# A change to a kernel

A Trainium2 kernel in raw Bass. Each change is traced through the code before it is run; then its result is given, and at the end why.

## The inputs

From the reference program:

~~~python
D_MODEL = 2048
BATCH = 1
SEQ = 512
DEPTH = 1
DEC_BATCH = 8
DEC_SEQ = 4
PAST_LEN = 4096
PAGE_SIZE = 128
MIX_A = D_MODEL // 2
MIX_B = D_MODEL - MIX_A
GDN_HEADS = 8
GDN_DK = MIX_A // GDN_HEADS
GDN_DV = MIX_A // GDN_HEADS
QK_W = GDN_HEADS * GDN_DK
QKV_W = 2 * QK_W + GDN_HEADS * GDN_DV
CONV_W = 4
CHUNK = 64
POOL_WINDOWS = (2, 4, 8, 16)
POOL_GROUPS = len(POOL_WINDOWS)
POOL_CH = MIX_B // POOL_GROUPS
POOL_BUF = max(POOL_WINDOWS) - 1
N_MEM = 256
X_HEADS = 4
X_HEAD_DIM = D_MODEL // X_HEADS
EPS = 1e-6
COL_ZA = QKV_W
COL_A = COL_ZA + GDN_HEADS * GDN_DV
COL_B = COL_A + GDN_HEADS
COL_U = COL_B + GDN_HEADS
COL_ZB = COL_U + MIX_B
IN_COLS = COL_ZB + MIX_B
kernel_name = "hymba_gdn_pool_memxattn_step"
_drawn_inputs = setup_inputs
def setup_inputs(seed: int = 0) -> dict:
    key = jax.random.key(seed)
    ks = jax.random.split(key, 26)
    f32 = jnp.float32
    n_l = DEPTH
    def nrm(k, shape, scale):
        return jax.random.normal(k, shape, f32) * scale
    def gain(k, shape):
        return 1.0 + 0.02 * jax.random.normal(k, shape, f32)
    dt = jnp.exp(jax.random.uniform(ks[11], (n_l, GDN_HEADS), f32, math.log(1e-3), math.log(1e-1)))
    dt_bias = dt + jnp.log(-jnp.expm1(-dt))
    a_log = jnp.log(jax.random.uniform(ks[12], (n_l, GDN_HEADS), f32, 1.0, 16.0))
    return {
        "x_prompt": nrm(ks[0], (BATCH, SEQ, D_MODEL), 1.0),
        "x_sample": nrm(ks[1], (DEC_BATCH, DEC_SEQ, D_MODEL), 1.0),
        "mem_prompt": nrm(ks[2], (BATCH, N_MEM, D_MODEL), 1.0),
        "cache_mem_k": nrm(ks[3], (n_l, DEC_BATCH, N_MEM, X_HEADS, X_HEAD_DIM), 1.0),
        "cache_mem_v": nrm(ks[4], (n_l, DEC_BATCH, N_MEM, X_HEADS, X_HEAD_DIM), 1.0),
        "state_delta": nrm(ks[5], (n_l, DEC_BATCH, GDN_HEADS, GDN_DK, GDN_DV), 0.1),
        "state_conv": nrm(ks[6], (n_l, DEC_BATCH, CONV_W - 1, QKV_W), 1.0),
        "state_pool": nrm(ks[7], (n_l, DEC_BATCH, POOL_BUF, MIX_B), 1.0),
        "norm_mix": gain(ks[8], (n_l, D_MODEL)),
        "w_in": nrm(ks[9], (n_l, D_MODEL, IN_COLS), D_MODEL ** -0.5),
        "conv_w": nrm(ks[10], (n_l, CONV_W, QKV_W), CONV_W ** -0.5),
        "a_log": a_log,
        "dt_bias": dt_bias,
        "gdn_norm": gain(ks[13], (n_l, GDN_DV)),
        "pool_w": nrm(ks[14], (n_l, POOL_GROUPS, POOL_CH, POOL_CH), POOL_CH ** -0.5),
        "pool_scale": gain(ks[15], (n_l, MIX_B)),
        "w_out": nrm(ks[16], (n_l, D_MODEL, D_MODEL), D_MODEL ** -0.5),
        "norm_mem": gain(ks[17], (n_l, D_MODEL)),
        "norm_cross": gain(ks[18], (n_l, D_MODEL)),
        "w_cq": nrm(ks[19], (n_l, D_MODEL, D_MODEL), D_MODEL ** -0.5),
        "w_ck": nrm(ks[20], (n_l, D_MODEL, D_MODEL), D_MODEL ** -0.5),
        "w_cv": nrm(ks[21], (n_l, D_MODEL, D_MODEL), D_MODEL ** -0.5),
        "w_co": nrm(ks[22], (n_l, D_MODEL, D_MODEL), D_MODEL ** -0.5),
        "norm_final": gain(ks[23], (D_MODEL,)),
    }
def setup_inputs(seed=0):
    import zlib
    import numpy as np
    out = dict(_drawn_inputs(seed))
    spreads = {}
    factors = {'gdn_norm': 7.543,
     'pool_scale': 8.0,
     'norm_mem': 2.824,
     'norm_cross': 8.0,
     'norm_final': 2.868}
    for name, (base, spread) in spreads.items():
        noise = np.random.default_rng([zlib.crc32(name.encode()), seed]).standard_normal(out[name].shape)
        drawn = base * np.exp(spread * noise) if base else spread * noise
        out[name] = jnp.asarray(drawn.astype(out[name].dtype))
    for name, factor in factors.items():
        out[name] = (out[name] * factor).astype(out[name].dtype)
    return out
~~~

## The kernel

This version passes the check below. Parts that the changes do not touch are left out, as marked.

~~~python
from contextlib import ExitStack
from dataclasses import dataclass
import numpy as np
import concourse.bass as bass
from concourse import mybir
F32 = mybir.dt.float32
F32R = mybir.dt.float32r
ALU = mybir.AluOpType
ACT = mybir.ActivationFunctionType
AX_X = mybir.AxisListType.X
P = 128
D = 2048
KT = D // P
SEQ = 512
NB, NT = 8, 4
NS = NB * NT
TOK = SEQ + NS
# ... lines 18 to 26 left out
COL_U = COL_A + 2 * HEADS
COL_ZB = COL_U + MIX
WINDOWS = (2, 4, 8, 16)
NG = 4
BUF = 15
EPS = 1e-6
# ... lines 33 to 39 stand in the diff
CSEG = 3 + NT
EXTN = 3 + SEQ + NB * CSEG
YN = EXTN - 3
USEG = BUF + NT
UN = BUF + SEQ + NB * USEG
NTILE = 116
# ... lines 46 to 49 left out
C_SUB = C_UP + T32
C_BLK, C_E16 = C_SUB + P, C_SUB + 2 * P
C_SINCL = C_E16 + BLK
# ... lines 53 to 55 left out
NCONST = C_INV + NG * 16
C_REQ = NCONST
NCONST_ALL = C_REQ + NB * NS
G_MIX, G_MEM, G_CROSS, G_FINAL, G_GDN, G_POOL = 0, 16, 32, 48, 64, 65
NGAIN = 73
NCONV = 4 * NQKV
def constants():
# ... lines 63 to 68 left out
    c[:, C_OWN:C_OWN + T32] = j % T32 // BLK == x // BLK
    c[:, C_UP:C_UP + T32] = (j % T32 < BLK) & (x >= BLK)
    c[:, C_SUB:C_SUB + P] = -1.0 * ((i // BLK == j // BLK) & (i > j))
    c[:, C_BLK:C_BLK + P] = i // BLK == j // BLK
    c[:, C_E16:C_E16 + BLK] = j % BLK == np.arange(BLK)[None, :]
# ... lines 74 to 88 left out
        self.sem, self.left_at = sem, left_at
# ... lines 90 to 94 left out
def build(nc, t):
    with ExitStack() as ctx:
        ARENA, ARENA_END = 16512, 229344
        def sem(name):
            return ctx.enter_context(nc.semaphore(name))
        def put(name, shape, dtype, at):
            return nc.alloc_sbuf_tensor_at(name, [P] + list(shape), dtype, offset=ARENA + 4 * at)
        def area(start, end):
            pos = [start]
            def take(name, shape, dtype=F32):
                n = int(np.prod(shape))
                o = put(name, shape, dtype, pos[0])
                pos[0] += -(-n // 8) * 8
                assert pos[0] <= end, (name, pos[0], end)
                return o
            take.pos = pos
# ... lines 111 to 126 left out
        cst = keep("cst", [NCONST])
# ... lines 128 to 131 left out
        M_W = keep.pos[0]
# ... lines 133 to 135 left out
        ident = cst[:, C_ID:C_ID + P]
        ones = cst[:, C_ONE:C_ONE + P]
        eps_col = cst[:, C_EPS:C_EPS + 1]
        pj = ctx.enter_context(nc.psum_tensor("pj", [P, 4, 512], F32))
        dk = ctx.enter_context(nc.psum_tensor("dk", [P, 4, 512], F32))
# ... lines 141 to 197 left out
        def split_low(dve, stage, j, q):
# ... lines 199 to 204 left out
            dve.tensor_tensor(lo[q][:], w[q][:], high_of(n, q)[:].bitcast(F32), ALU.subtract).then_inc(lo_split, 1)
# ... lines 206 to 235 left out
        take = area(M_W, M_END - 576)
# ... lines 237 to 256 left out
        MEM_PARTS = ((0, 0), (0, 1), (1, 0), (1, 1), (0, 2), (1, 2), (0, 3), (1, 3))
# ... lines 258 to 262 left out
        def x_stats(act, n, src, rows):
# ... lines 264 to 276 left out
            act.activation(stat[0:rows, o + 1:o + 2], stat[0:rows, o:o + 1], ACT.Sqrt, scale=1.0 / D,
# ... lines 278 to 282 left out
        def x_turn(pe, src, drained, slot, part, rows):
            at_least(pe, x_bank, drained)
            for m in range(4):
                k = 4 * part + m
# ... lines 287 to 289 left out
        def x_take_high(act, c, slot, part, dst, lo, rows, g0):
            act.wait_ge(x_turned, c + 1)
            for m in range(4):
                k = 4 * part + m
                a = act.activation(dst[:, k, bass.ds(lo, rows)], dk[:, slot % 3, m * rows:(m + 1) * rows], ACT.Copy,
                                   scale=gain[:, g0 + k:g0 + k + 1])
            a.then_inc(x_high, 1)
        def x_take_low(dve, nhigh, slot, part, hi, dst, lo, rows, g0):
            dve.wait_ge(x_high, nhigh + 1)
            for m in range(4):
                k = 4 * part + m
                a = dve.scalar_tensor_tensor(dst[:, k, bass.ds(lo, rows)], dk[:, slot % 3, m * rows:(m + 1) * rows],
                                             gain[:, g0 + k:g0 + k + 1], hi[:, k, bass.ds(lo, rows)].bitcast(F32),
                                             ALU.mult, ALU.subtract)
# ... lines 304 to 309 left out
        def x_cols_high(act, j, b, rows):
            act.wait_ge(x_scaled, scaled_before(j) + 2 + b)
            for k in range(4 * b, 4 * b + 4):
                a = act.activation(a_hi[:, k, j * P - P:j * P - P + rows], xs_cols[:, k, 0:rows], ACT.Copy,
                                   scale=gain[:, G_MIX + k:G_MIX + k + 1])
            a.then_inc(x_high, 1)
        def x_cols_low(dve, j, b, rows):
# ... lines 317 to 319 left out
            for k in range(4 * b, 4 * b + 4):
                a = dve.scalar_tensor_tensor(a_lo[:, k, at], xs_cols[:, k, 0:rows], gain[:, G_MIX + k:G_MIX + k + 1],
                                             a_hi[:, k, at].bitcast(F32), ALU.mult, ALU.subtract)
            a.then_inc(x_bank, 1)
        def pool_mem(pool):
            for j in range(1, 6):
# ... lines 326 to 329 left out
                for b in range(4):
                    pool.tensor_tensor(xs_cols[:, 4 * b:4 * b + 4, 0:rows], xts[:, 4 * b:4 * b + 4, 0:rows],
                                       rbc[:, 0:rows].unsqueeze(1).to_broadcast([P, 4, rows]), ALU.mult).then_inc(x_scaled, 1)
        def x_block(j):
            return NS if j == 5 else P
        def sp_mem(sp):
            sp.dma_start(xin[0][:], t["mem_prompt"][0, 0:P, :]).then_inc(x_loaded, 16)
            sp.dma_start(cst[:, 0:NFIRST], t["consts"][:, 0:NFIRST]).then_inc(const_loaded, 16)
            for q in range(3):
# ... lines 339 to 341 left out
                if q == 1:
                    sp.dma_start(cst[:, NFIRST:NCONST], t["consts"][:, NFIRST:NCONST]).then_inc(ab_loaded, 16)
# ... lines 344 to 425 left out
        def pe_mem(pe):
# ... lines 427 to 434 left out
            def turn_mem(c):
                def step(pe):
                    block, part = MEM_PARTS[c]
# ... lines 438 to 441 left out
                    x_turn(pe, xin[block], c - 2, c, part, P)
# ... lines 443 to 484 left out
        def take_natural(eng, g, m):
# ... lines 486 to 492 left out
            a = eng.tensor_scalar(o, i, over, None, ALU.mult) if m else eng.activation(o, i, ACT.Copy, scale=over)
            a.then_inc(pj_read, 2)
        def act_mem(act):
# ... lines 496 to 503 left out
            def take_mem(c):
                block, part = MEM_PARTS[c]
                x_take_high(act, c, c, part, hm_hi, block * P, P, G_MEM)
# ... lines 507 to 533 left out
        def dve_mem(dve):
# ... lines 535 to 543 left out
            def take_mem(c):
                block, part = MEM_PARTS[c]
                x_take_low(dve, c, c, part, hm_hi, hm_lo, block * P, P, G_MEM)
# ... lines 547 to 593 left out
        hc = low_area("hc", [4, 5])
        comp = low_area("comp", [CH + 1, BLK])
        xs = low_area("xs", [CH + 1, BLK])
        xt = low_area("xt", [CH + 1, BLK])
        take = area(M_DELTA, M_ROWS)
# ... lines 599 to 607 left out
        u32 = take("u32", [CH, T32])
        uu = take("uu", [CH, P])
        fold = take("fold", [CH, P])
        take("sq_end", [2 * TOK - CH * P])
        t32 = put("t32", [CH, T32], F32, take.pos[0] - 2 * TOK)
        s32 = put("s32", [CH, T32], F32, take.pos[0] - 2 * TOK + CH * T32)
# ... lines 614 to 626 stand in the diff
        sqo_high = put("sqo_high", [TOK], F32R, vbk_at)
        sqo_low = put("sqo_low", [TOK], F32R, vbk_at + TOK)
        sq_split = Reused(x_high, high_before(6))
        take = area(M_B + 10 * TOK, M_B + 16 * TOK)
        s0 = take("s0", [NB, P])
        zraw = take("zraw", [TOK])
# ... lines 633 to 636 left out
        kds = take("kds", [P])
# ... lines 638 to 643 left out
        kd = vbk[:, SEQ:2 * SEQ].rearrange("p (c n) -> p c n", c=CH)
        ds_, dbs, lts, us, ats, rt, tmp, qs_, os_ = (smp[:, i, :] for i in range(9))
        incl = cst[:, C_INCL:C_INCL + P]
        by_block = lambda x: x.rearrange("p (a i) -> p a i", i=BLK)
        S_ = slice(0, NS)
        S2 = slice(0, 2 * NS)
        def per_chunk(x):
            return x.unsqueeze(1).to_broadcast([P, CH, P])
# ... lines 652 to 655 left out
        (qk_silu, vz_silu, sq_done, ssq_done, ln_done, rn_done, d_ready, d_exp, eg_ready, kq_normed, qg_ready,
         dmi_ready, db_ready, kk_done, at_ready, lt_ready, u_ready, kd_ready, v_turned, vb_ready) = (
            sem(n) for n in (
                "qk_silu", "vz_silu", "sq_done", "ssq_done", "ln_done", "rn_done", "d_ready", "d_exp", "eg_ready",
                "kq_normed", "qg_ready", "dmi_ready", "db_ready", "kk_done", "at_ready", "lt_ready",
                "u_ready", "kd_ready", "v_turned", "vb_ready"))
        tt_done, t_next = sem("tt_done"), sem("t_next")
        t0_done, t_ready, ltm_ready, p1_done, p1_ready, tu_done, u_next = (
            sem(n) for n in ("t0_done", "t_ready", "ltm_ready", "p1_done", "p1_ready", "tu_done", "u_next"))
        masked, comp_ready, own_ready, rep_done, sub_step = (
# ... lines 666 to 671 stand in the diff
        (ks_done, r_ready, vn_done, vn_ready, so_done, s_ready, s_stored, ksq_done, qs_ready, rt_step, rt_ready,
         rt_turned, rs_ready, vns_done, vns_ready, vx_ready, os_done, os_ready, s0_scaled, sup_done, s0_new,
         s0_stored) = (sem(n) for n in (
            "ks_done", "r_ready", "vn_done", "vn_ready", "so_done", "s_ready", "s_stored", "ksq_done", "qs_ready",
            "rt_step", "rt_ready", "rt_turned", "rs_ready", "vns_done", "vns_ready", "vx_ready", "os_done", "os_ready",
# ... lines 677 to 683 left out
        take = area(M_W + 4096, M_W + 8192)
# ... lines 685 to 688 left out
        take = area(M_B, M_B + 10 * TOK)
# ... lines 690 to 708 left out
        def pool_rows(pool):
            pool.wait_ge(x_bank, banked_before(6))
            pool.wait_ge(vec_turned, 3)
            pool.memset(comp[:], 0.0)
# ... lines 713 to 726 left out
        def act_rows(act, q):
# ... lines 728 to 732 left out
            if q == 0:
# ... lines 734 to 736 left out
                step(act.activation(head_col[H_, 3:4], head_col[H_, 2:3], ACT.Copy, scale=-1.0))
            if q == 1:
# ... lines 739 to 742 left out
                step(act.activation(r_e[H_, :], r_e[H_, :], ACT.Exp, scale=-1.0))
# ... lines 744 to 750 left out
        def dve_rows(dve, q):
# ... lines 752 to 755 left out
            if q == 0:
                dve.wait_ge(ab_high, 1)
                dve.tensor_tensor(ab[:, :, AB_LOW], ab_f[:], ab[:, :, AB_HIGH].bitcast(F32), ALU.subtract).then_inc(ab_low, 1)
# ... lines 759 to 775 left out
            if q == "sums":
# ... lines 777 to 792 left out
                dve.tensor_tensor(b, a[:, :, P - 1:P].to_broadcast([HEADS, CH, P]), a, ALU.subtract)
                a, b = (r[H_, SEQ:TOK].rearrange("p (c n) -> p c n", c=NB) for r in (r_g, r_egl))
                step(dve.tensor_tensor(b, a[:, :, NT - 1:NT].to_broadcast([HEADS, NB, NT]), a, ALU.subtract))
                assert rd[0] == ROWD_GC
# ... lines 797 to 799 left out
            if q == 3:
                dve.wait_ge(col_turned, 1)
                dve.tensor_copy(cols[:, :, 0:4, :], dk[:, 2, 0:128].rearrange("p (q b h) -> p q b h", q=4, b=4))
                dve.tensor_copy(cols[S_, :, 4, :], dk[S_, 2, 128:160].rearrange("p (q h) -> p q h", q=4)).then_inc(cols_ready, 1)
        rd = [0]
        ROWD_GC = 20
        def pe_cols(pe):
            pe.wait_ge(row_ready, 1)
            for i, r in enumerate((r_g, r_beta, r_egl, r_nb)):
                for b in range(4):
                    pe.transpose(dk[:, 2, i * 32 + b * 8:i * 32 + b * 8 + 8], r[H_, b * P:(b + 1) * P], ident[H_, H_])
                mm = pe.transpose(dk[S_, 2, 128 + i * 8:136 + i * 8], r[H_, SEQ:TOK], ident[H_, H_])
# ... lines 812 to 870 left out
        def act_delta(act, n, q, cast, rows, late_take=lambda: None):
            if q == 3:
# ... lines 873 to 877 left out
                act.activation(vns[NS:2 * NS, :], vns[S_, :], ACT.Copy).then_inc(vns_copied.sem, 1)
            if q == 0:
# ... lines 880 to 897 left out
                act.activation(rn[:, 0:TOK], rn[:, 0:TOK], ACT.Exp, scale=-0.5)
                act.activation(rn[:, TOK:2 * TOK], rn[:, TOK:2 * TOK], ACT.Exp, scale=-0.5,
                               bias=cst[:, C_LNQ:C_LNQ + 1]).then_inc(rn_done, 1)
                act.wait_ge(d_ready, n + 1)
                act.activation(dd[:, 0, 0:SEQ], dd[:, 0, 0:SEQ], ACT.Exp)
                act.activation(ds_[S_, :], ds_[S_, :], ACT.Exp).then_inc(d_exp, 1)
                act.activation(gcb[:], gcb[:], ACT.Exp).then_inc(eg_ready, 1)
            if q == 1:
                cast()
                act.wait_ge(tiles_zero, 1)
                act.wait_ge(lt_ready, n + 1)
                at_least(act, p1_done, NLEV * n)
                for r in range(4):
                    at = slice(r * T32, (r + 1) * T32)
# ... lines 912 to 919 stand in the diff
                tiles32 = lambda b, m: dk[:, b, 0:CH * m].rearrange("p (c n) -> p c n", c=CH)
                act.wait_ge(p1_done, NLEV * n + 1)
                act.activation(s32[:], tiles32(0, T32), ACT.Copy, scale=-1.0).then_inc(p1_ready, 1)
                late_take()
                act.wait_ge(p1_done, NLEV * n + 2)
                act.activation(s32[:], tiles32(0, T32), ACT.Copy, scale=-1.0).then_inc(p1_ready, 1)
# ... lines 926 to 938 left out
                act.activation(s64[2 * T32:4 * T32, :, :], tiles32(0, 2 * T32)[2 * T32:4 * T32], ACT.Copy, scale=-1.0).then_inc(p1_ready, 1)
                act.wait_ge(tu_done, NLEV * n + 3)
                act.activation(uu[0:2 * T32, :, 2 * T32:4 * T32], tiles32(1, 2 * T32)[0:2 * T32], ACT.Copy).then_inc(u_next, 1)
            if q == 3:
# ... lines 943 to 949 left out
                act.activation(halves(rno), dk[:, 0:2, 0:HALF], ACT.Ln, scale=1.0 / P, bias=eps_col).then_inc(oln_done, 1)
                act.wait_ge(oln_done, n + 1)
                act.activation(rno, rno, ACT.Exp, scale=-0.5).then_inc(rno_ready, 1)
                act.preload_act_table(ACT.Silu)
        CONV_C = 3
        def strip(x, r):
            o, n = (0 if r < 2 else strip_size(r - 2)), strip_size(r)
            return x[:, r % 2, o:o + n].rearrange("p (c j i) -> p c j i", c=CH + 1, j=strip_rows(r))
        def substitute(eng, n):
            for j in range(BLK - 1):
                eng.wait_ge(sub_step, NSUB * n + 2 * j + 1)
                eng.tensor_tensor(xt[:, :, j + 1:BLK], strip(dk, j // 4)[:, :, j % 4, j % 4:],
                                  xs[:, :, j:j + 1].to_broadcast([P, CH + 1, BLK - 1 - j]), ALU.mult).then_inc(sub_step, 1)
                eng.wait_ge(sub_step, NSUB * n + 2 * j + 2)
                eng.tensor_tensor(xs[:, :, j + 1:BLK], xs[:, :, j + 1:BLK], xt[:, :, j + 1:BLK], ALU.add).then_inc(sub_step, 1)
        def start_columns(eng):
            eng.tensor_copy(xs[:], cst[:, C_E16:C_E16 + BLK].unsqueeze(1).to_broadcast([P, CH + 1, BLK])).then_inc(sub_step, 1)
        def dve_delta(dve, n, q, split, conv):
# ... lines 968 to 973 stand in the diff
                dve.wait_ge(sq_done, n + 1)
                dve.wait_ge(sq_split.sem, sq_split.at(4 * n + 1))
                dve.tensor_tensor(sq_low[:], SQ[:], sq_high[:].bitcast(F32), ALU.subtract).then_inc(sq_split.sem, 1)
                split()
                conv()
                at_least(dve, oa_done, n)
                dve.wait_ge(cols_ready, 1)
                dve.tensor_copy(hc[:, :, 0:4], cols[:, :, 0:4, bass.ds(n, 1)].rearrange("p q b o -> p q (b o)"))
                dve.tensor_copy(hc[S_, :, 4:5], cols[S_, :, 4, bass.ds(n, 1)]).then_inc(hc_ready, 1)
# ... lines 983 to 987 left out
                for c in range(CH):
                    dve.tensor_scalar(d_[:, c, :], gcb[:, c * P:(c + 1) * P], hc[:, 0, c:c + 1], 0.0, ALU.subtract, ALU.min)
                dve.tensor_scalar(ds_[S_, :], gcb[S_, SEQ:TOK], hc[S_, 0, 4:5], 0.0, ALU.subtract, ALU.min).then_inc(d_ready, 1)
# ... lines 991 to 993 left out
            if q == 1:
# ... lines 995 to 998 left out
                dve.tensor_tensor(lts[S_, :], dk[S_, 2, 0:NS], dbs[S_, :], ALU.mult).then_inc(lt_ready, 1)
                dve.wait_ge(lt_ready, n + 1)
                dve.tensor_tensor(fold[:], lt[:], per_chunk(cst[:, C_SUB:C_SUB + P]), ALU.mult)
                dve.tensor_tensor(us[S_, :], lts[S_, :], cst[S_, C_SSUB:C_SSUB + NS], ALU.mult).then_inc(masked, 1)
                dve.wait_ge(masked, n + 1)
# ... lines 1004 to 1021 stand in the diff
                substitute(dve, n)
                spread(dve, n)
                dve.wait_ge(v_turned, n + 1)
                dve.tensor_tensor(vb, dk[:, 3, :].rearrange("p (c n) -> p c n", c=CH),
                                  hc[:, 1, 0:4].unsqueeze(2).to_broadcast([P, CH, P]), ALU.mult).then_inc(vb_ready, 1)
# ... lines 1027 to 1034 left out
            if q == 3:
                for c in range(CH):
                    if c > 0:
                        dve.wait_ge(ks_done, 3 * n + c)
                        dve.scalar_tensor_tensor(rr[:], dk[:, 0, 0:P], hc[:, 3, c:c + 1], vb[:, c, :], ALU.mult,
# ... lines 1040 to 1046 left out
                    if c == 2:
                        dve.wait_ge(rt_turned, n + 1)
                        dve.tensor_copy(rs_s[S_, :], dk[S_, 2, P:2 * P]).then_inc(rs_ready, 1)
                    if c == 3:
                        dve.wait_ge(vns_done, n + 1)
                        dve.tensor_copy(vns[S_, :], dk[S_, 0, P:2 * P]).then_inc(vns_ready, 1)
# ... lines 1053 to 1068 left out
                dve.tensor_tensor(sqo_low[:], sqo, sqo_high[:].bitcast(F32), ALU.subtract).then_inc(sq_split.sem, 1)
# ... lines 1070 to 1075 left out
        def spread(dve, n):
            dve.wait_ge(sub_step, NSUB * n + NSUB)
            dve.tensor_tensor(u32[:].rearrange("p c (a i) -> p c a i", i=BLK),
                              xs[:, 0:CH, :].unsqueeze(2).to_broadcast([P, CH, T32 // BLK, BLK]),
                              by_block(cst[:, C_OWN:C_OWN + T32]).unsqueeze(1).to_broadcast([P, CH, T32 // BLK, BLK]), ALU.mult)
            dve.tensor_tensor(by_block(us[S_, :]), xs[S_, CH, :].unsqueeze(1).to_broadcast([NS, NS // BLK, BLK]),
                              by_block(cst[S_, C_BLK:C_BLK + NS]), ALU.mult).then_inc(u_ready, 1)
            dve.wait_ge(u_ready, n + 1)
            dve.transpose(t32[:].rearrange("p c n -> p (c n)"), u32[:].rearrange("p c n -> p (c n)")).then_inc(t0_done, 1)
        def sample_r(dve, n):
# ... lines 1086 to 1091 left out
            dve.tensor_tensor(tmp, vs[:, SEQ:TOK], tmp, ALU.subtract).then_inc(rt_step, 1)
            dve.wait_ge(rt_step, 2 * n + 2)
            dve.tensor_tensor(rt, tmp, betab[:, SEQ:TOK], ALU.mult).then_inc(rt_ready, 1)
        def pool_delta(pool, n, q, old, last=lambda: None):
            if q != 2:
                last()
            if q == 0:
# ... lines 1099 to 1102 left out
                pool.tensor_tensor(dbs[S_, :], ds_[S_, :], betab[S_, SEQ:TOK], ALU.mult).then_inc(db_ready, 1)
                pool.wait_ge(db_ready, n + 1)
                pool.tensor_tensor(d_, d_, per_chunk(incl), ALU.mult)
                pool.tensor_tensor(ds_[S_, :], ds_[S_, :], cst[S_, C_SINCL:C_SINCL + NS], ALU.mult).then_inc(dmi_ready, 1)
# ... lines 1107 to 1116 left out
            if q == 3:
                pool.wait_ge(ksq_done, 2 * n + 1)
                pool.wait_ge(s0_loaded, 16 * n + 16)
                pool.tensor_tensor(s0[:], s0[:], sample3(gcb[:])[:, :, NT - 1:NT].to_broadcast([P, NB, P]),
# ... lines 1121 to 1123 left out
                pool.tensor_tensor(vx[S2, :, :], vns[S2, :].unsqueeze(1).to_broadcast([2 * NS, NB // 2, P]),
                                   cst[S2, C_BM:C_BM + NB // 2].unsqueeze(2).to_broadcast([2 * NS, NB // 2, P]),
# ... lines 1126 to 1128 left out
        def pe_delta(n):
            chunk = lambda x, c: x[:, c * P:(c + 1) * P]
            def norms(pe):
# ... lines 1132 to 1137 left out
                for i in range(4):
                    for part in (sq_high, sq_low):
                        mm = pe.matmul(dk[:, i, 0:HALF], ones_r[:], part[:, i // 2, (i % 2) * HALF:(i % 2 + 1) * HALF],
                                       start=part is sq_high, stop=part is sq_low)
                mm.then_inc(ssq_done, 1)
            def gram(pe):
# ... lines 1144 to 1147 left out
                pe.matmul(dk[S_, 2, 0:2 * NS].rearrange("p (r n) -> p r n", r=2), kq[:, 0, SEQ:TOK], kq[:, 0:2, SEQ:TOK],
                          start=True, stop=True)
                pe.transpose(dk[S_, 2, P:2 * P], kq[:, 0, SEQ:TOK], ident)
                for c in range(CH):
                    mm = pe.transpose(chunk(dk[:, 3], c), chunk(kq[:, 0], c), ident)
                mm.then_inc(kk_done, 1)
            def replicate(pe):
# ... lines 1155 to 1164 stand in the diff
                pe.wait_ge(vz_silu, n + 1)
                for c in range(CH):
                    mm = pe.transpose(chunk(dk[:, 3], c), chunk(vs, c), ident)
                mm.then_inc(v_turned, 1)
            tile32 = lambda x, r, c: x[r * T32:(r + 1) * T32, c, :]
            out32 = lambda b, r, c: dk[r * T32:(r + 1) * T32, b, c * T32:(c + 1) * T32]
# ... lines 1171 to 1222 left out
            def v_new(c):
                def step(pe):
                    if c == 0:
# ... lines 1226 to 1228 left out
                        pe.wait_ge(at_ready, n + 1)
# ... lines 1230 to 1233 left out
            def state_o(c):
                def step(pe):
# ... lines 1236 to 1240 left out
                    pe.matmul(dk[:, 2, 0:P], kd[:, c, :], vn[:], start=True, stop=True)
# ... lines 1242 to 1254 left out
            def sample_pick(pe):
                pe.wait_ge(ks_taken, n + 1)
                for g in range(2):
                    mm = pe.matmul(dk[:, 2, 256 + NS * g:256 + NS * g + NS], ksv[:, g, :], cst[:, C_SEL:C_SEL + NS],
                                   start=True, stop=True)
                mm.then_inc(ksq_done, 1)
            def sample_turn(pe):
                pe.wait_ge(rt_ready, n + 1)
                pe.wait_ge(s_ready, 4 * n + 2)
                pe.transpose(dk[S_, 2, P:2 * P], rt, ident).then_inc(rt_turned, 1)
            def sample_v(pe):
                pe.matmul(dk[S_, 0, P:2 * P], us[S_, :], rs_s[S_, :], start=True, stop=True).then_inc(vns_done, 1)
            def sample_o(pe):
                pe.wait_ge(vns_ready, n + 1)
                pe.wait_ge(s_ready, 4 * n + 4)
                pe.matmul(dk[:, 2, P:P + NS], vns[S_, :], ats[S_, :], start=True, stop=True).then_inc(os_done, 1)
            def sample_s(pe):
                pe.wait_ge(kds_copied.sem, kds_copied.at(n + 1))
                pe.wait_ge(vx_ready, n + 1)
                for r in range(2):
                    half = slice(r * NS, (r + 1) * NS)
                    mm = pe.matmul(dk[:, r, :], kds[half, :], vx[half, :, :].rearrange("p b n -> p (b n)"), start=True, stop=True)
                mm.then_inc(sup_done, 1)
            def o_norm(pe):
                pe.wait_ge(sq_split.sem, sq_split.at(4 * n + 4))
                pe.wait_ge(s0_new, n + 1)
                for b in range(2):
                    for part in (sqo_high, sqo_low):
                        mm = pe.matmul(dk[:, b, 0:HALF], ones_r[:], part[:, b * HALF:(b + 1) * HALF],
                                       start=part is sqo_high, stop=part is sqo_low)
# ... lines 1285 to 1300 left out
        def sp_delta(sp, n, q):
            if q == 0:
# ... lines 1303 to 1305 left out
                for i, o in enumerate((gcb, betab)):
                    sp.dma_start(o[:], row_d[i, bass.ds(n, 1), :].to_broadcast([P, TOK])).then_inc(row_loaded, 16)
# ... lines 1308 to 1366 left out
        def act_rows_all(act, q):
            for part in ((0,), (1,), (), (2,))[q]:
                act_rows(act, part)
        def dve_heads(dve):
            def body(h):
                for q in range(4):
# ... lines 1373 to 1377 left out
                    if is_first(h):
# ... lines 1379 to 1388 left out
                        for part in ((0,), (1,), ("sums",), (3,))[q]:
                            dve_rows(dve, part)
# ... lines 1391 to 1426 left out
        take = area(M_W, M_DELTA)
# ... lines 1428 to 1431 left out
        take = area(M_DELTA, M_HIMIX)
        pw = take("pw", [2, 2, P])
        take = area(M_ROWS, M_END)
# ... lines 1435 to 1446 left out
        take = area(M_DELTA + 2 * 2 * P, M_HIMIX + 6 * TOK)
# ... lines 1448 to 1454 left out
        def keys_in(eng, dst, b, first, loaded, quarters):
            for i in quarters:
                cols = slice(first + i * dst.shape[-1], first + (i + 1) * dst.shape[-1])
                src = t["cache_mem_k"][0, b].rearrange("(g m) h d -> m g (h d)", m=T32)
                eng.dma_start(dst[i * T32:(i + 1) * T32], src[:, :, cols]).then_inc(loaded.sem, 16)
        def keys_out(eng, src, b, tile, step, first, n, stored, quarters):
            for i in quarters:
                dst = keysT_d[b, first * T32:(first + n) * T32, tile + step * i, :].rearrange("(j d) m -> d j m", d=T32)
# ... lines 1463 to 1487 left out
        def sp_pool(sp):
            def body(g):
                first = is_first(g)
                for q in range(4):
                    load_ahead(sp, "pool", g, q)
                    if first:
                        sp_delta(sp, HEADS - 1, q)
                    if q == 0:
                        if first:
# ... lines 1497 to 1500 left out
                        if not first:
# ... lines 1502 to 1505 left out
                    if q == 2 and not first:
# ... lines 1507 to 1509 left out
                    if not first:
                        load_units(sp, 4 * (g - 1) + q, SP_QUARTERS)
                if first:
# ... lines 1513 to 1521 left out
        def act_pool(act):
            def body(g):
                first = is_first(g)
                for q in range(4):
                    if not first:
# ... lines 1527 to 1530 left out
                    if q == 0 and not first:
                        act_ust(act, g - 1, 1)
                    if first:
# ... lines 1534 to 1585 left out
        def mix_take_low(dve, m):
            a, b = MIX_PARTS[m]
            dve.wait_ge(mix_high, m + 1)
            dve.tensor_tensor(mix_lo[:, a:b, :], mixo[:, a:b, :], mix_hi[:, a:b, :].bitcast(F32), ALU.subtract).then_inc(mix_low, 1)
        def dve_windows(dve, g, i):
# ... lines 1591 to 1604 left out
            dve.tensor_tensor(other[:, 0:16], src[:, BUF:BUF + 16], cst[:, C_INV + 16 * g:C_INV + 16 * g + 16], ALU.mult).then_inc(win_step, 1)
            wn[0] += 1
            dve.wait_ge(win_step, wn[0])
            dve.tensor_tensor(dpool[:, i, 0:16], other[:, 0:16], ux[:, BUF:BUF + 16], ALU.subtract)
            dve.scalar_tensor_tensor(dpool[:, i, 16:SEQ], src[:, BUF + 16:BUF + SEQ], iw, ux[:, BUF + 16:BUF + SEQ], ALU.mult, ALU.subtract)
            dve.scalar_tensor_tensor(sample3(dpool[:, i]), u_sample(src)[:, :, BUF:USEG], iw, u_sample(ux[:])[:, :, BUF:USEG],
                                     ALU.mult, ALU.subtract).then_inc(d_tile, 1)
# ... lines 1612 to 1675 left out
        def pe_pool(pe):
            def body(g):
                first = is_first(g)
                steps = delta_steps(HEADS - 1) if first else [{}, {}, {}, {}]
                if not first:
# ... lines 1681 to 1683 left out
                for q in range(4):
                    w = 4 * (16 + g) + q
                    if first and q == 0:
                        pe.wait_ge(st_ready, 24)
                    if not first:
# ... lines 1689 to 1698 left out
        take = area(M_W, M_HIMIX)
# ... lines 1700 to 1709 left out
        assert take.pos[0] + 1536 <= M_HIMIX
        kin_late = put("kin_late", [BLOCKS, P], F32, take.pos[0])
        kout_late = [put("kout_late0", [2, BLOCKS, T32], F32, take.pos[0] + BLOCKS * P),
                     put("kout_late1", [2, BLOCKS, T32], F32, M_C + C_INCL)]
        assert C_INCL + 2 * MEM <= C_INV
# ... lines 1715 to 1764 left out
        def act_out(act):
            def body(j):
                for q in range(4):
# ... lines 1768 to 1775 left out
                    act.activation(a_hi[:, bass.ds(i, 1), :].rearrange("p o n -> p (o n)"), x2[q % 2][:], ACT.Copy,
                                   scale=gain[:, bass.ds(G_CROSS + i, 1)]).then_inc(h_high, 1)
# ... lines 1778 to 1782 left out
        def dve_out(dve):
            def body(j):
                for q in range(4):
# ... lines 1786 to 1802 left out
                    dve.scalar_tensor_tensor(a_lo[:, bass.ds(i, 1), :].rearrange("p o n -> p (o n)"), x2[q % 2][:],
                                             gain[:, bass.ds(G_CROSS + i, 1)],
                                             a_hi[:, bass.ds(i, 1), :].rearrange("p o n -> p (o n)").bitcast(F32),
                                             ALU.mult, ALU.subtract).then_inc(h_low, 1)
# ... lines 1807 to 1852 left out
        assert M_T + 12 * KH * HALF <= M_END - 64 - 2 * NB * NS
# ... lines 1854 to 1923 left out
        def t_make(dve, S, idx):
# ... lines 1925 to 1942 left out
            dve.tensor_tensor(q_t1[:, i, :], q_both[:, 0, second_half], q_both[:, 0, first_half], ALU.subtract)
            dve.tensor_tensor(q_tt[u][:, 1, :], q_both[:, 1, second_half], q_both[:, 0, second_half], ALU.subtract).then_inc(S.t_step.sem, 1)
            dve.wait_ge(S.t_step.sem, S.t_step.at(base + 2))
            dve.tensor_tensor(q_tt[u][:, 0, :], q_both[:, 1, second_half], q_t1[:, i, :], ALU.subtract).then_inc(S.t_step.sem, 1)
            dve.wait_ge(S.t_step.sem, S.t_step.at(base + 3))
            dve.tensor_tensor(q_tt[u][:, 2, :], q_tt[u][:, 0, :], q_both[:, 1, first_half], ALU.subtract).then_inc(S.t_step.sem, 1)
        def t_split(dve, S, idx):
# ... lines 1950 to 1952 left out
            dve.tensor_tensor(q_t[kh][:, :, 1, m, :], q_tt[idx % 2][:], q_t[kh][:, :, 0, m, :].bitcast(F32), ALU.subtract).then_inc(
                S.t_low.sem, 1)
        def t1_split(dve, S, kh):
            rows = slice(kh * KH, (kh + 1) * KH)
            dve.wait_ge(S.t1_high.sem, S.t1_high.at(kh + 1))
            dve.tensor_tensor(a_lo[:, rows, second_half], q_t1[:, rows, :], a_hi[:, rows, second_half].bitcast(F32),
                              ALU.subtract).then_inc(S.t1_low.sem, 1)
        def part_sums(dve, S, G):
# ... lines 1961 to 1964 left out
            for n, (o, a, b, op) in enumerate(((5, 3, 4, ALU.add), (3, 0, 3, ALU.subtract), (1, 5, 0, ALU.subtract),
                                               (6, 2, 1, ALU.subtract))):
# ... lines 1967 to 1969 left out
        def part_to_low(dve, S, G, o):
# ... lines 1971 to 1974 left out
            dve.tensor_tensor(part_low[G % 2][:, o], q_parts[G % 2][:, o], part_high[:, q_slot(n)].bitcast(F32),
                              ALU.subtract).then_inc(S.part_split.sem, 1)
        def combine(dve, S, G, o):
# ... lines 1978 to 1989 left out
            if o == 4:
                dve.wait_ge(S.rest_out.sem, S.rest_out.at(base + 3))
                dve.tensor_tensor(c21, c22, q_bank(o), ALU.subtract).then_inc(S.rest_out.sem, 1)
# ... lines 1993 to 2048 left out
        def act_cq(act):
            for q in range(4):
                if q < 3:
                    cast_high(act, "cq", 0, q + 1)
                if q == 1:
                    act.wait_ge(sums_done, 1)
                    act.activation(col2[:, 0:4], dk[:, 0, 0:4], ACT.Sqrt, scale=1.0 / D, bias=eps_col)
                    act.activation(rsb[:], dk[:, 1, 0:NS], ACT.Sqrt, scale=1.0 / D, bias=eps_col).then_inc(col2_root, 1)
# ... lines 2057 to 2122 left out
        take = area(M_C + C_ONE, M_W)
# ... lines 2124 to 2128 left out
        take = area(M_RAW, M_RAW + 3584)
# ... lines 2130 to 2132 left out
        take = area(M_W + 12288, M_END - 64 - NB * NS)
# ... lines 2134 to 2160 left out
        def load_keys(sp, h, r, first=0, end=4):
            sp.dma_start(key_place[keys_at(h, r)][:, first:end], keysT_d[2 * first + r:2 * end:2, :, DT * h:DT * h + DT, :].rearrange(
# ... lines 2163 to 2186 left out
        mx_done = Reused(at_ready, HEADS)
        nmax = Reused(u_ready, HEADS)
        prb_ready = Reused(kd_ready, HEADS)
# ... lines 2190 to 2211 left out
        def split_product(dve, w):
# ... lines 2213 to 2215 left out
            dve.tensor_tensor(low_co[w % 4][:], raw_co[w % 4][:], high_wide[w % 2][:].bitcast(F32), ALU.subtract).then_inc(lo_split, 1)
# ... lines 2217 to 2246 left out
        def queries(dve, h):
            at_least(dve, sk_done, 2 * h)
            for g in range(4):
                a = dve.tensor_tensor(qm[g][:], qs[:, DT * h:DT * h + DT, :].unsqueeze(1).to_broadcast([P, 2, DT, NS]),
                                      own[:, 2 * g:2 * g + 2, :].unsqueeze(2).to_broadcast([P, 2, DT, NS]), ALU.mult)
            a.then_inc(qm_ready.sem, 1)
        def probabilities(dve, h):
            dve.wait_ge(prt_ready.sem, prt_ready.at(h + 1))
            at_least(dve, svr_turned, h)
            for r in range(2):
                a = dve.tensor_tensor(pmb[:, :, r], prt[:].rearrange("p m g n -> p g m n"),
                                      own[:, r::2, :].unsqueeze(2).to_broadcast([P, 4, 2, NS]), ALU.mult)
# ... lines 2259 to 2323 left out
        def act_exps(act, h):
            act.wait_ge(nmax.sem, nmax.at(h + 1))
            at_least(act, p_turned, h if h < XH - 1 else 0)
            for i in range(4):
                a = act.activation(prbs[h][:, i, :], scp(h)[:, i // 2, (i % 2) * 256:(i % 2) * 256 + 256], ACT.Exp,
                                   scale=col2[:, i:i + 1], bias=m4[:, 4 + i:5 + i], accum_out=m4[:, 8 + i:9 + i])
# ... lines 2330 to 2333 left out
        def dve_turned(dve, h):
            dve.wait_ge(pt_high.sem, pt_high.at(h + 1))
            dve.tensor_tensor(pt_lo[h][:], scp(h), pt_hi[h][:].bitcast(F32), ALU.subtract).then_inc(pt_low.sem, 1)
# ... lines 2337 to 2339 left out
        def dve_turned_values(dve, h):
            dve.wait_ge(vt_high.sem, vt_high.at(h + 1))
            dve.tensor_tensor(vt_lo[h][:], vt_raw[h][:], vt_hi[h][:].bitcast(F32), ALU.subtract).then_inc(vt_low.sem, 1)
# ... lines 2343 to 2383 left out
        def dve_attention(dve):
# ... lines 2385 to 2392 left out
            def over_sums(h):
# ... lines 2394 to 2396 left out
                dve.tensor_tensor(prbs[h][:], prbs[h][:], m4[:, 0:4].unsqueeze(2).to_broadcast([P, 4, MEM]), ALU.mult).then_inc(prb_ready.sem, 1)
            dve.tensor_tensor(qs[:], qx[:, :, SEQ:TOK], rsb[:].unsqueeze(1).to_broadcast([P, KT, NS]), ALU.mult).then_inc(qs_scaled, 1)
# ... lines 2399 to 2446 left out
        def sp_products(sp):
            sp.wait_ge(p_turned.sem, p_turned.at(XH))
            load_half_rows(sp, 0)
            for u in range(24):
# ... lines 2451 to 2456 left out
                if step in (3, 4):
# ... lines 2458 to 2460 left out
                    elif step == 3:
                        sp.dma_start(gain_rows[:], t["norm_final"].rearrange("(o n) -> o n", o=1).to_broadcast([P, D])).then_inc(gain_loaded.sem, 16)
                        sp.dma_start(s_rows[S_, :], x2s_d.rearrange("t k a i -> t (k a i)")).then_inc(xs_loaded.sem, 16)
# ... lines 2464 to 2503 left out
        def dve_product(dve, w, m):
            c, h = divmod(w, XH)
            dve.wait_ge(vw_high.sem, vw_high.at(2 * w + m + 1))
            dve.tensor_tensor(vw_lo[c // 3][h][:, m, :], bank_of(2 * w + m), vw_hi[c // 3][h][:, m, :].bitcast(F32),
                              ALU.subtract).then_inc(vw_low.sem, 1)
# ... lines 2509 to 2629 left out
        def dve_rows_unit(dve, u):
# ... lines 2631 to 2655 left out
            def scale(n, c):
# ... lines 2657 to 2683 left out
        def act_rows_unit(act, u):
# ... lines 2685 to 2692 left out
            def root(n):
                rows = rows_of(n)
                act.wait_ge(row_summed.sem, row_summed.at(TURN[n] + 1))
                act.activation(ssq[rows, n, 5:6], ssq[rows, n, 4:5], ACT.Sqrt, scale=1.0 / D, bias=eps_col[rows, :]).then_inc(row_root.sem, 1)
            def scale(n):
                act.wait_ge(row_over.sem, row_over.at(TURN[n] + 1))
                act.wait_ge(row_gained.sem, row_gained.at(GAINED[n]))
                for c in (0, 1):
                    act.activation(chunk_at(n, c), chunk_at(n, c), ACT.Copy, scale=ssq[rows_of(n), n, 6:7]).then_inc(row_scaled_a.sem, 1)
# ... lines 2702 to 2799 left out
    for i, (name, shape) in enumerate(OUTPUTS):
# ... lines 2801 to 2804 left out
~~~

## The check

Each version is built for the chip and then run in the instruction-level simulator with its race detector on. The run must end, and the outputs must be finite and agree with the reference within bounds. A version can fail by a data race, a semaphore race, a deadlock, NaN or inf, wrong values, a read of memory that it has not written, or a refusal by the build. The simulator fills memory that was never written with NaN and refuses most reads of bytes that still belong to an earlier tile.

## Change 1, to the kernel above

~~~diff
--- before.py
+++ after.py
@@ -33,7 +33,7 @@
 CH = SEQ // P
 LEVELS = 7
 BLK, L0 = 16, 4
-strip_rows = lambda r: min(4, BLK - 1 - 4 * r)
+strip_rows = lambda r: 4
 strip_width = lambda r: BLK - 1 - 4 * r
 strip_size = lambda r: 5 * strip_rows(r) * strip_width(r)
 OWN_BANK = strip_size(0) + strip_size(2)
@@ -614,13 +614,16 @@
         s64 = put("s64", [CH, 2 * T32], F32, take.pos[0] - 2 * TOK + 2 * CH * T32)
         fold_at = take.pos[0] - 2 * TOK
         ksv = put("ksv", [2, P], F32, take.pos[0] - 2 * TOK + 4 * CH * T32)
-        own_row = put("own_row", [2, OWN_BANK], F32, take.pos[0] - 2 * TOK)
-        assert 2 * OWN_BANK <= 2 * TOK
+        strip_at = [2 * sum(strip_size(i) for i in range(r)) for r in range(5)]
+        own_parts = put("own_parts", [strip_at[4]], F32R, take.pos[0] - 2 * TOK)
+        assert strip_at[4] <= 2 * TOK + SEQ
         vbk_at = take.pos[0]
         vbk = take("vbk", [2 * TOK])
         smp = take("smp", [9, NS])
         kqs = take("kqs", [2, NS])
         ones_r = take("ones_r", [P], F32R)
+        blk_r = take("blk_r", [P], F32R)
+        comp_parts = take("comp_parts", [2, CH + 1, BLK], F32R)
         SQ = put("sq", [2, TOK], F32, fold_at)
         sq_high = put("sq_high", [2, TOK], F32R, vbk_at)
         sq_low = put("sq_low", [2, TOK], F32R, fold_at)
@@ -666,6 +669,7 @@
             sem(n) for n in ("masked", "comp_ready", "own_ready", "rep_done", "sub_step"))
         tiles_zero = sem("tiles_zero")
         ks_taken, kqs_ready = sem("ks_taken"), sem("kqs_ready")
+        comp_cast, comp_split = sem("comp_cast"), sem("comp_split")
         kds_copied, vns_copied = Reused(squared, 7), Reused(rooted, 7)
         NLEV = LEVELS - L0
         NSUB = 2 * (BLK - 1) + 1
@@ -912,8 +916,11 @@
                     a = act.activation(lt4[at, :, BLK:T32], lt[at, :, r * T32 + BLK:(r + 1) * T32], ACT.Copy,
                                        scale=cst[at, C_UP + BLK:C_UP + BLK + 1])
                 a.then_inc(ltm_ready, 1)
+                for c in range(CH):
+                    a = act.activation(kd[:, c, :], dk[:, 3, c * P:(c + 1) * P], ACT.Copy, scale=hc[:, 2, c:c + 1])
+                a.then_inc(kd_ready, 1)
                 rows()
-                act.wait_ge(kd_ready, n + 1)
+                act.wait_ge(at_ready, n + 1)
                 act.activation(kds[NS:2 * NS, :], kds[S_, :], ACT.Copy).then_inc(kds_copied.sem, 1)
             if q == 2:
                 cast()
@@ -968,6 +975,7 @@
             if q == 0:
                 if is_first(n):
                     dve.tensor_copy(ones_r[:], ones)
+                    dve.tensor_copy(blk_r[:], cst[:, C_BLK:C_BLK + P])
                 dve.wait_ge(qk_silu, n + 1)
                 dve.tensor_tensor(SQ[:], kq[:, 0:2], kq[:, 0:2], ALU.mult).then_inc(sq_done, 1)
                 dve.tensor_tensor(sq_high[:], kq[:, 0:2], kq[:, 0:2], ALU.mult).then_inc(sq_split.sem, 1)
@@ -1004,18 +1012,22 @@
                 dve.tensor_reduce(comp[:, 0:CH, :], fold[:].rearrange("p c (a i) -> p c i a", i=BLK), AX_X, ALU.add)
                 dve.tensor_reduce(comp[S_, CH, :], us[S_, :].rearrange("p (a i) -> p i a", i=BLK), AX_X, ALU.add).then_inc(comp_ready, 1)
                 dve.wait_ge(comp_ready, n + 1)
+                dve.tensor_copy(comp_parts[:, 0], comp[:]).then_inc(comp_cast, 1)
+                dve.wait_ge(comp_cast, n + 1)
+                dve.tensor_tensor(comp_parts[:, 1], comp[:], comp_parts[:, 0].bitcast(F32), ALU.subtract).then_inc(comp_split, 1)
+                dve.wait_ge(comp_split, n + 1)
+                both = comp_parts[:].bitcast(F32).rearrange("p h c i -> p (h c) i")
                 for r in range(4):
                     m, w = strip_rows(r), strip_width(r)
-                    a = dve.tensor_tensor(strip(own_row, r), comp[:, :, BLK - w:BLK].unsqueeze(2).to_broadcast([P, CH + 1, m, w]),
-                                          cst[:, C_E16 + 4 * r:C_E16 + 4 * r + m].unsqueeze(1).unsqueeze(3).to_broadcast(
-                                              [P, CH + 1, m, w]), ALU.mult)
+                    shape = [P, 2 * (CH + 1), m, w]
+                    a = dve.tensor_tensor(own_parts[:, strip_at[r]:strip_at[r + 1]].rearrange("p (c j i) -> p c j i", c=2 * (CH + 1), j=m),
+                                          both[:, :, BLK - w:BLK].unsqueeze(2).to_broadcast(shape),
+                                          cst[:, C_E16 + 4 * r:C_E16 + 4 * r + m].unsqueeze(1).unsqueeze(3).to_broadcast(shape), ALU.mult)
                 a.then_inc(own_ready, 1)
                 dve.wait_ge(dmi_ready, n + 1)
                 dve.tensor_tensor(at_[:], kk[:, :, P:2 * P], d_, ALU.mult)
+                dve.tensor_scalar(kds[S_, :], dk[S_, 2, P:2 * P], hc[S_, 2, 4:5], None, ALU.mult)
                 dve.tensor_tensor(ats[S_, :], dk[S_, 2, NS:2 * NS], ds_[S_, :], ALU.mult).then_inc(at_ready, 1)
-                dve.tensor_tensor(kd, dk[:, 3, :].rearrange("p (c n) -> p c n", c=CH),
-                                  hc[:, 2, 0:4].unsqueeze(2).to_broadcast([P, CH, P]), ALU.mult)
-                dve.tensor_scalar(kds[S_, :], dk[S_, 2, P:2 * P], hc[S_, 2, 4:5], None, ALU.mult).then_inc(kd_ready, 1)
                 start_columns(dve)
                 split()
                 dve.wait_ge(rep_done, n + 1)
@@ -1155,10 +1167,12 @@
                 pe.wait_ge(own_ready, n + 1)
                 pe.wait_ge(at_ready, n + 1)
                 pe.wait_ge(kd_ready, n + 1)
-                blk = cst[:, C_BLK:C_BLK + P]
-                for b in range(2):
-                    e = strip_size(b) + strip_size(b + 2)
-                    mm = pe.matmul(dk[:, b, 0:e], blk, own_row[:, b, 0:e], start=True, stop=True)
+                for r in range(4):
+                    o, e = (0 if r < 2 else strip_size(r - 2)), strip_size(r)
+                    for part in range(2):
+                        first = strip_at[r] + part * e
+                        mm = pe.matmul(dk[:, r % 2, o:o + e], blk_r[:], own_parts[:, first:first + e],
+                                       start=(part == 0), stop=(part == 1))
                 mm.then_inc(rep_done, 1)
             def turn_v(pe):
                 pe.wait_ge(kd_ready, n + 1)
~~~

### Trace

1. Hunks in order.
- `strip_rows` becomes 4 for every r: `strip_size(3)` goes from 5·3·3=45 to 5·4·3=60.
- `own_row` is replaced by `own_parts` (F32R) at `fold_at`; new takes `blk_r`, `comp_parts`.
- New semaphores `comp_cast`, `comp_split`.
- ScalarE q==1 now writes `kd` from `dk[:, 3]`, increments `kd_ready`, waits `at_ready` before the `kds` copy.
- VectorE fills `blk_r` on the first head.
- VectorE q==1 splits `comp` into high and low, writes `own_parts`, moves the `kds` write ahead of `at_ready`, drops the `kd` write.
- `replicate` becomes 8 matmuls into `dk` banks 0 and 1.

2. Sizes. Widths are 15, 11, 7, 3; `strip_size` is 300, 220, 140, 60. `strip_at` = [0, 600, 1040, 1320, 1440]. TOK = 544, so the assert reads 1440 <= 1088+512 = 1600 and holds.

3. Where does `own_parts` lie? `fold` (512) plus `sq_end` (576) span 1088 words from `fold_at`; `vbk_at` = `fold_at`+1088. `own_parts` runs 352 words further, over `vbk[:, 0:352]`. `kd` is `vbk[:, 512:1024]`, so it is untouched. The old `own_row` held 2·440 = 880 words and stayed below `vbk`. The definition of `vb` is left out; the assert's `+ SEQ` suggests `vbk[:, 0:SEQ]`.

4. Earlier users of `vbk[:, 0:352]`. `sq_high` (1088 words at `vbk_at`) is read by TensorE in `norms`, which increments `ssq_done`; `gram` needs the normalised `kq`, which follows `rn_done` and so `ssq_done`. VectorE reads the gram result for `lt_ready` before writing `own_parts`, so that chain orders it. The previous head's `sqo_high` and `vb` readers precede this head's `sq_high` write, which is older code. Later user: `vb` is written after `dve.wait_ge(rep_done, n + 1)`, and `rep_done` rides the last `replicate` matmul. The Trainium skill, "TensorE: Matmul & The Clock Gate", states that matmuls complete in program order, so all reads of `own_parts` are done by then.

5. `own_parts` over `fold`: the reduce of `fold` precedes the reduce that increments `comp_ready`, and `dve.wait_ge(comp_ready, n + 1)` stands before the writes, as for `own_row`. `t32`, `s32`, `s64` (`spread`, q==2) and `ksv` are written after `rep_done`.

6. `comp_parts`. `comp` is [5,16], zeroed by `pool.memset(comp[:], 0.0)`, so rows 32..127 of chunk 4 are defined. The copy follows `comp_ready`; the subtraction follows `comp_cast >= n+1`; the products follow `comp_split >= n+1`. Each semaphore gains 1 per head: head 0 waits 1, head 7 waits 8. Reuse on head n+1: the readers of head n increment `own_ready`, which reaches VectorE through `rep_done`. An F32R output with a `.bitcast(F32)` subtraction has the same form as `sq_high`/`sq_low`; all operands are SBUF, starting at partition 0.

7. Layout. `both` is "p (h c) i", 10×16, contiguous. For r=0 the output is 600 = 10·4·15 words in order (h, c, j, i): words 0..299 high, 300..599 low. `replicate` reads `first = strip_at[r] + part*e`: r=0 gives 0 and 300, r=3 gives 1320 and 1380, ending at 1440. Multiplying by the 0/1 columns of `C_E16` keeps each part exact. For r=3 the columns are `C_E16+12..+16`, inside the 16-wide block. Access patterns have three free dims, as before.

8. PSUM groups. r=0: bank 0, columns 0:300, start then accumulate. r=1: bank 1, 0:220. r=2: bank 0, 300:440. r=3: bank 1, 220:280. Does the start of r=2 damage r=0? The Trainium skill, "PSUM — Partial Sum Buffer", states that a first matmul clears the written bits of the bank and not the data. Group r=0 is closed before r=2 opens, so its sum stays; r=2's second matmul finds bits set by its own first. All extents are even and under 512.

9. `substitute`: j=12..14 reads `strip(dk, 3)[:, :, j % 4, j % 4:]` with offset `strip_size(1)` = 220 and j dimension 4; row 3 is computed and unread. Width 3−(j%4) equals `BLK-1-j`: 3, 2, 1. Reader and writer agree.

10. `blk_r`: written on head 0 without an increment, followed by the `sq_done` instruction and waits on it; first read in `replicate` after `own_ready`. `ones_r` has the same position. `C_BLK` must be loaded; the wait covering `ab_loaded` is left out, and `C_BLK` may lie past `NFIRST`. On the first head `dve_rows(dve, 0)` may run before or after `dve_delta`; those lines are left out.

11. ScalarE `kd`. Is `dk[:, 3]` written? `act.wait_ge(lt_ready, n + 1)` precedes it; `lt_ready` comes from a VectorE read of gram output after `kk_done`, whose last instruction is the bank-3 transpose. `hc` was written before `hc_ready`, earlier on VectorE than `lt_ready`. Write-after-read on `kd` over `sq_high`: the chain of step 4 passes through `lt_ready`. Bank conflict: VectorE in that window reads `kk` and `dk[S_, 2]`. With the sources of `lts` and `ats` in bank 2 and `kk` of 4×256 words, `kk` fills banks 0 and 1, not 3. TensorE next writes bank 3 in `turn_v` after `kd_ready`; VectorE reads it only after `v_turned`. The scale pointer `hc[:, 2, c:c+1]` is fp32 SBUF. `kd_ready` still gains 1 per head, so `Reused(kd_ready, HEADS)` agrees.

12. `kds`. The write now precedes the `ats` instruction that increments `at_ready`; ScalarE waits `at_ready`. The increment rides the later instruction, the pattern used with `masked` and `d_ready`, where one increment closes the earlier VectorE writes too. The read of bank 2 by `kds` is now covered by `at_ready`, which `replicate` and `v_new` wait on. No wait line is removed on VectorE. Previously `kd_ready` implied `at_ready`; `turn_v` now needs only bank 3, which `kd_ready` covers.

13. Deadlock? ScalarE reaches `kd_ready` after `lt_ready` and `p1_done >= NLEV*n`; it then waits `at_ready`, which VectorE gives after `dmi_ready` from GpSimd and without ScalarE's later work. On head 0 `rows()` sits between, as before; `dve_rows(1)` placement relative to the delta step is unchanged, and `kd_ready` was formerly later than `at_ready`, so the wait is weaker.

14. Space and semaphores: `blk_r` 128 and `comp_parts` 160 words, 288 words more in `area(M_DELTA, M_ROWS)`; its bounds are left out. Two more semaphores; the total is not visible.

15. Weighing. No certain fault appears in the printed lines. The riskiest new access is the VectorE write of `own_parts` into `vbk[:, 0:352]`, closed backward by the `lt_ready` chain and forward by `dve.wait_ge(rep_done, n + 1)`. Next come the ScalarE read of bank 3, closed by `act.wait_ge(lt_ready, n + 1)`, and the area assert. The forecast is a pass, with a race or build refusal as residual risks.

Verdict before the run: it passes the check (chance of passing: 66 in 100).

### Result

The version passed the check.

## Why change 1 passed

A near version failed with a data race:

~~~text
PsumBankConflict: PSUM bank conflict (core 0): DVE READ(dk) and the earlier Activation READ(dk) both use PSUM bank 6, partitions 0-31, and nothing orders them: the earlier instruction is Activation instruction #248 and engine DVE is only synchronized with Activation instructions through #235.
Prior Instruction I-1759 : ACT Activation out=[dt.float32@kds_135_set:[[128, 32], [1, 128]]] in=[dt.float32@dk_set+1152:[[2048, 32], [1, 128]], 0, dt.float32@hc_96_set+14:[[20, 32], [1, 1]], 0] func=ActivationFunctionType.Copy  update:S[kd_ready]++1
[cut]
~~~

From that version to this one:

~~~diff
--- before.py
+++ after.py
@@ -918,8 +918,8 @@
                 a.then_inc(ltm_ready, 1)
                 for c in range(CH):
-                    act.activation(kd[:, c, :], dk[:, 3, c * P:(c + 1) * P], ACT.Copy, scale=hc[:, 2, c:c + 1])
-                act.activation(kds[S_, :], dk[S_, 2, P:2 * P], ACT.Copy, scale=hc[S_, 2, 4:5]).then_inc(kd_ready, 1)
+                    a = act.activation(kd[:, c, :], dk[:, 3, c * P:(c + 1) * P], ACT.Copy, scale=hc[:, 2, c:c + 1])
+                a.then_inc(kd_ready, 1)
                 rows()
-                act.wait_ge(kd_ready, n + 1)
+                act.wait_ge(at_ready, n + 1)
                 act.activation(kds[NS:2 * NS, :], kds[S_, :], ACT.Copy).then_inc(kds_copied.sem, 1)
             if q == 2:
@@ -1027,4 +1027,5 @@
                 dve.wait_ge(dmi_ready, n + 1)
                 dve.tensor_tensor(at_[:], kk[:, :, P:2 * P], d_, ALU.mult)
+                dve.tensor_scalar(kds[S_, :], dk[S_, 2, P:2 * P], hc[S_, 2, 4:5], None, ALU.mult)
                 dve.tensor_tensor(ats[S_, :], dk[S_, 2, NS:2 * NS], ds_[S_, :], ALU.mult).then_inc(at_ready, 1)
                 start_columns(dve)
~~~

The tightest place is PSUM: the change moves the scaling of the turned keys from VectorE to ScalarE while VectorE still reads `dk`. The rule comes from the Trainium skill, "PSUM — Partial Sum Buffer": two engines on one bank and quadrant at the same time collide, read against read and disjoint columns included. The message agrees for two reads; it is cut before VectorE's columns.

The near version also scaled the sample rows on ScalarE: `act.activation(kds[S_, :], dk[S_, 2, P:2 * P], ...)`, I-1759. Its offset 1152 is 2·512+128, and its bank 6 fits `dk[:, 2]` after the four banks of `pj`. The other party is a VectorE read of that bank on partitions 0-31, likely `dk[S_, 2, NS:2 * NS]` for `ats`; the message is cut before naming it. That read waits on `dmi_ready`, not on `kd_ready`, so nothing ordered the two.

This version keeps the bank-2 read on VectorE, `dve.tensor_scalar(kds[S_, :], dk[S_, 2, P:2 * P], ...)`, ahead of the instruction that increments `at_ready`. In its changed lines ScalarE reads only `dk[:, 3, ...]`, after `lt_ready`. VectorE's next printed read of bank 3, for `vb`, comes after `v_turned`, behind `turn_v`'s `pe.wait_ge(kd_ready, n + 1)`. Since `kd_ready` no longer covers `kds`, the ScalarE copy waits on `at_ready`. No run on the chip is shown.

The trace in hindsight. Step 11 decided it: it placed VectorE's reads in banks 0 to 2 and ScalarE's new read in bank 3, closed by `lt_ready` and `kd_ready`; step 12 tied `kds` to `at_ready`. Step 15 ranked the bank question second, behind `own_parts` over `vbk`. Resting on left-out lines: step 3 (`vb`), step 4 (the waits of `gram`), step 5 (the write of `ksv`), step 10 (load of `C_BLK`), step 11 (banks of `kk` inferred from its shape, waits before `lt_ready`), step 13 (placement of `dve_rows(1)`), step 14 (area bounds). The pass settles for the build and simulator that the 288 words and two semaphores fit, and that `C_BLK` is loaded in time.

To carry over. When a PSUM read moves from VectorE to ScalarE, list every bank and quadrant the other engine reads in the same window, disjoint columns included, and find the semaphore between them. Then recheck what each moved increment still covers.
